# A change to a kernel

A Trainium2 kernel in Tile. Each change is traced through the code before it is run; then its result is given, and at the end why.

## The inputs

From the reference program:

~~~python
D_MODEL = 2048
BATCH = 1
SEQ = 256
DEPTH = 1
CHUNK = 64
N_META = 16
LEAD = 128
Q_BLOCK = 128
EPS = 1e-6
CONV_DIM = 512
CONV_W = 3
ML_HEADS = 4
ML_DK = 256
ML_DV = 256
ML_DIM = ML_HEADS * ML_DV
DA_HEADS = 4
DA_HD = 64
DA_VD = 2 * DA_HD
DA_DIM = DA_HEADS * DA_VD
D_FF = 5632
FFN_CONV_W = 3
N_BRANCH = 3
D_IN = 3 * CONV_DIM + 2 * ML_HEADS * ML_DK + 2 * ML_DIM + 2 * ML_HEADS + 4 * DA_HEADS * DA_HD + DA_DIM + N_BRANCH * D_MODEL
kernel_name = "hybrid_gated_conv_mlstm_diffattn_encoder"
_drawn_inputs = setup_inputs
def setup_inputs(seed: int = 0) -> dict:
    key = jax.random.key(seed)
    ks = jax.random.split(key, 24)
    nrm = lambda k, shape, s: jax.random.normal(k, shape, jnp.float32) * s
    b_if = jnp.stack([nrm(ks[5], (DEPTH, ML_HEADS), 0.1),
                      jnp.linspace(3.0, 6.0, ML_HEADS)[None, :] + nrm(ks[6], (DEPTH, ML_HEADS), 0.1)], axis=1)
    return {
        "x": nrm(ks[0], (BATCH, SEQ, D_MODEL), 1.0),
        "meta": nrm(ks[1], (N_META, D_MODEL), 1.0),
        "norm_mix": 1.0 + nrm(ks[2], (DEPTH, D_MODEL), 0.02),
        "w_in": nrm(ks[3], (DEPTH, D_MODEL, D_IN), D_MODEL ** -0.5),
        "conv_a": nrm(ks[4], (DEPTH, CONV_W, CONV_DIM), CONV_W ** -0.5),
        "b_if": b_if,
        "ml_norm": 1.0 + nrm(ks[7], (DEPTH, ML_DIM), 0.02),
        "da_lambda": nrm(ks[8], (DEPTH, 4, DA_HD), 0.1),
        "da_norm": 1.0 + nrm(ks[9], (DEPTH, DA_VD), 0.02),
        "w_br_a": nrm(ks[10], (DEPTH, CONV_DIM, D_MODEL), CONV_DIM ** -0.5),
        "w_br_m": nrm(ks[11], (DEPTH, ML_DIM, D_MODEL), ML_DIM ** -0.5),
        "w_br_d": nrm(ks[12], (DEPTH, DA_DIM, D_MODEL), DA_DIM ** -0.5),
        "w_out": nrm(ks[13], (DEPTH, D_MODEL, D_MODEL), D_MODEL ** -0.5),
        "norm_ffn": 1.0 + nrm(ks[14], (DEPTH, D_MODEL), 0.02),
        "w_up": nrm(ks[15], (DEPTH, D_MODEL, 2 * D_FF), D_MODEL ** -0.5),
        "conv_ffn": nrm(ks[16], (DEPTH, FFN_CONV_W, D_FF), FFN_CONV_W ** -0.5),
        "conv_ffn_b": nrm(ks[17], (DEPTH, D_FF), 0.02),
        "w_down": nrm(ks[18], (DEPTH, D_FF, D_MODEL), D_FF ** -0.5),
        "norm_f": 1.0 + nrm(ks[19], (D_MODEL,), 0.02),
    }
def setup_inputs(seed=0):
    import zlib
    import numpy as np
    out = dict(_drawn_inputs(seed))
    spreads = {}
    factors = {'ml_norm': 8.0, 'da_norm': 6.512, 'norm_ffn': 4.143, 'conv_ffn_b': 6.173, 'norm_f': 2.916}
    for name, (base, spread) in spreads.items():
        noise = np.random.default_rng([zlib.crc32(name.encode()), seed]).standard_normal(out[name].shape)
        drawn = base * np.exp(spread * noise) if base else spread * noise
        out[name] = __import__('jax').numpy.asarray(drawn.astype(out[name].dtype))
    for name, factor in factors.items():
        out[name] = (out[name] * factor).astype(out[name].dtype)
    return out
~~~

## The kernel

This version passes the check below.

~~~python
from collections import deque
from contextlib import ExitStack
import numpy as np
import concourse.bass as bass
import concourse.tile as tile
from concourse import mybir
from concourse._compat import with_exitstack
F32 = mybir.dt.float32
F32R = mybir.dt.float32r
AF = mybir.ActivationFunctionType
ALU = mybir.AluOpType
PSUM = bass.MemoryType.PSUM
P = 128
DM = 2048
KT = DM // P
NMETA = 16
SEQ = 256
TOK = NMETA + SEQ
SKIP = NMETA - 2
TQ = TOK - SKIP
NH = 4
FF = 5632
FT = FF // P
FG = 2
FGT = FT // FG
EPS = 1e-6
NEG = -1.0e30
LAM_INIT = 0.2
BLK = 8
HOLD = 9
HEAD, HCH = 3, 4
KTILES = [(0, 16), (16, 128), (144, 128)]
QTILES = [(14, 2, 16), (16, 128, 144), (144, 128, 272)]
ORIGIN = [15, 79, 207]
C_AX, C_AB, C_AC, C_Q, C_K, C_V, C_O = 0, 4, 8, 12, 20, 28, 36
COL_IF = 5632
COL_D = COL_IF + 2 * NH
def _const_layout():
    off, o = {}, 0
    for name, n in (
        ("mlm0", 17), ("mlm1", 145), ("mlm2", 273),
        ("dam0", 16), ("dam1", 144), ("dam2", 272),
        ("nt0_0", 17), ("nt1_0", 145), ("nt1_1", 145),
        ("nt2_0", 273), ("nt2_1", 273), ("nt2_2", 273),
        ("sel", NH * 128),
    ):
        off[name] = (o, n)
        o += n
    return off, o
COFF, CW = _const_layout()
def _constants():
    c = np.zeros((P, CW), np.float32)
    def put(name, a):
        o, n = COFF[name]
        c[: a.shape[0], o : o + n] = a
    for i, (q0, nq, nk) in enumerate(QTILES):
        t = q0 + np.arange(nq)[:, None]
        s = np.arange(nk)[None, :]
        put(f"mlm{i}", np.concatenate([np.zeros((nq, 1)), np.where(s <= t, 0.0, NEG)], 1).astype(np.float32))
        cid = lambda a: np.where(a < NMETA, 0, 1 + (a - NMETA) // 64)
        put(f"dam{i}", np.where(cid(s) <= cid(t), 0.0, NEG).astype(np.float32))
        for k, (k0, n) in enumerate(KTILES):
            if k0 >= nk:
                continue
            tt = k0 + np.arange(n)[:, None]
            ss = np.arange(-1, nk)[None, :]
            a = (tt <= ORIGIN[i]).astype(np.float32) - (tt <= ss).astype(np.float32)
            put(f"nt{i}_{k}", a)
    sel = np.zeros((NH, NH, 128), np.float32)
    for h in range(NH):
        sel[h, h] = 1.0
    put("sel", sel.reshape(NH, -1))
    return c
VEC = {}
VW = 0
for _n, _w in (("g_mix", KT), ("g_ffn", KT), ("g_f", KT), ("conv_a", 12), ("ml_norm", 8), ("da_norm", 1),
               ("conv_f", 3 * FT), ("conv_fb", FT), ("b_if", 8), ("lam", 256)):
    VEC[_n] = (VW, _w)
    VW += _w
def _blocks():
    jobs = _jobs()
    out = []
    head, jobs = jobs[:HEAD], jobs[HEAD:]
    for k in range(0, KT, HCH):
        for (name, c0), _, _ in head:
            out += [(name, i, c0) for i in range(k, k + HCH)]
    for (name, c0), k0, K in jobs:
        out += [(name, i, c0) for i in range(k0, k0 + K)]
    return out
def _jobs():
    jobs = []
    base_d = [("w_in", COL_D + i * 128) for i in range(12)]
    w = lambda i: ("w_in", i * 128)
    ga = lambda b, ct: ("w_in", COL_D + 1536 + b * DM + ct * 128)
    for h in range(NH):
        for part in range(3):
            jobs.append((base_d[part * 4 + h], 0, KT))
    for i in range(4):
        for c in (C_AX, C_AC, C_AB):
            jobs.append((w(c + i), 0, KT))
    for ct in range(KT):
        jobs.append((ga(0, ct), 0, KT))
        jobs.append((("w_br_a", ct * 128), 0, 4))
    for h in range(NH):
        for c in (C_Q, C_K, C_V, C_O):
            for j in range(2):
                jobs.append((w(c + 2 * h + j), 0, KT))
    for ct in range(KT):
        jobs.append((ga(2, ct), 0, KT))
        jobs.append((("w_br_d", ct * 128), 0, 4))
    for ct in range(KT):
        jobs.append((ga(1, ct), 0, KT))
        jobs.append((("w_br_m", ct * 128), 0, 8))
    for ct in range(KT):
        jobs.append((("w_out", ct * 128), 0, KT))
    for g in range(FG):
        for f in range(g * FGT, (g + 1) * FGT):
            jobs.append((("w_up", f * 128), 0, KT))
            jobs.append((("w_up", FF + f * 128), 0, KT))
        for ct in range(KT):
            jobs.append((("w_down", ct * 128), g * FGT, FGT))
    return jobs
NSLAB = -(-len(_blocks()) // BLK)
class Stream:
    def __init__(self, nc, pools, src, tick, ahead, nraw):
        self.nc, self.src, self.tick = nc, src, tick
        self.praw, self.psplit = pools
        self.ahead, self.nraw = ahead, nraw
        self.raw, self.part, self.after_load = {}, {}, {}
        self.nload = self.nsplit = self.n = 0
    def load_to(self, i):
        while self.nload < min(i, NSLAB):
            t = self.praw.tile([P, BLK * P], F32, tag="raw", name="w_raw")
            self.nc.sync.dma_start(t, self.src[self.nload])
            if self.nload in self.after_load:
                self.after_load[self.nload]()
            self.raw[self.nload] = t
            self.nload += 1
    def split_to(self, i):
        while self.nsplit < min(i, NSLAB):
            s = self.nsplit
            self.load_to(s + 1)
            raw = self.raw.pop(s)
            hi = self.psplit.tile([P, BLK * P], F32R, tag="hi", name="w_hi")
            lo = self.psplit.tile([P, BLK * P], F32R, tag="lo", name="w_lo")
            self.nc.scalar.copy(hi, raw)
            self.nc.vector.tensor_tensor(lo, raw, hi.bitcast(F32), op=ALU.subtract)
            self.part[s] = (hi, lo)
            self.nsplit += 1
            self.load_to(s + 1 + self.nraw)
    def block(self):
        s, j = divmod(self.n, BLK)
        self.n += 1
        if j == 0:
            self.split_to(s + 1 + self.ahead)
            self.part.pop(s - 1, None)
            self.tick()
        hi, lo = self.part[s]
        return hi[:, j * P : (j + 1) * P], lo[:, j * P : (j + 1) * P]
@with_exitstack
def encoder_layer_kernel(ctx: ExitStack, tc, xT, wst, wif, vecs, eye, consts, outT):
    nc = tc.nc
    V, S, G, T = nc.vector, nc.scalar, nc.gpsimd, nc.tensor
    base = ctx.enter_context(tc.tile_pool(name="base", bufs=1))
    praw = ctx.enter_context(tc.tile_pool(name="praw", bufs=5))
    psplit = ctx.enter_context(tc.tile_pool(name="psplit", bufs=4))
    small = ctx.enter_context(tc.tile_pool(name="small", bufs=6))
    work = ctx.enter_context(tc.tile_pool(name="work", bufs=2))
    psum = ctx.enter_context(tc.tile_pool(name="psum", bufs=8, space=PSUM))
    def bank():
        return psum.tile([P, 512], F32, tag="ps", name="ps")
    vec = base.tile([P, VW], F32, name="vec")
    ident = base.tile([P, P], F32, name="ident")
    ones = base.tile([P, P], F32, name="ones")
    V.memset(ones, 1.0)
    nhalf = base.tile([P, 4], F32, name="nhalf")
    V.memset(nhalf, -0.5)
    warm = base.tile([P, 1], F32, name="warm")
    S.activation(warm, ones[:, 0:1], AF.Copy, scale=ones[:, 0:1])
    def vs(name, i=0, n=1):
        o = VEC[name][0] + i
        return vec[:, o : o + n]
    deferred = deque()
    background = deque()
    NACT = 2
    hold = [HOLD]
    def tick():
        hold[0] -= 1
        while deferred and hold[0] < 0:
            deferred.popleft()()
        if background and hold[0] < 0:
            gens = [background[i] for i in range(min(NACT, len(background)))]
            g = gens[0]
            background.remove(g)
            try:
                next(g)
            except StopIteration:
                return
            background.insert(min(NACT - 1, len(background)), g)
    done = set()
    def mark(key, g):
        yield from g
        done.add(key)
    def drain(key=None):
        while background if key is None else key not in done:
            tick()
    stream = Stream(nc, (praw, psplit), wst, tick, ahead=3, nraw=5)
    def mm3(o, xh, xl, k, c0, c1, start, stop):
        wh, wl = stream.block()
        T.matmul(o, wh, xh[:, k, c0:c1], start=start, stop=False)
        T.matmul(o, wh, xl[:, k, c0:c1], start=False, stop=False)
        T.matmul(o, wl, xh[:, k, c0:c1], start=False, stop=stop)
    def proj(K, xh, xl, ks, c0, c1, evac):
        ps = bank()
        o = ps[:, : c1 - c0]
        for i in range(K):
            mm3(o, xh, xl, ks + i, c0, c1, i == 0, i == K - 1)
        deferred.append(lambda: evac(o))
    def split(hi, lo, src):
        S.copy(hi, src)
        V.tensor_tensor(lo, src, hi.bitcast(F32), op=ALU.subtract)
    def split_scaled(hi, lo, src, g):
        S.activation(hi, src, AF.Copy, scale=g)
        V.scalar_tensor_tensor(lo, src, g, hi.bitcast(F32), op0=ALU.mult, op1=ALU.subtract)
    def rstd_cols(acc, cols, out):
        ps = bank()
        n = len(cols)
        for j, (a, m) in enumerate(cols):
            T.matmul(ps[:m, j : j + 1], acc[:, a : a + m], ones[:, 0:1], start=True, stop=True)
        ms = small.tile([P, 4], F32, tag="ms", name="ms")
        V.memset(ms, 1.0)
        for j, (a, m) in enumerate(cols):
            V.tensor_scalar(ms[:m, j : j + 1], ps[:m, j : j + 1], 1.0 / DM, EPS, op0=ALU.mult, op1=ALU.add)
        G.tensor_tensor(out[:, :n], ms[:, :n], nhalf[:, :n], op=ALU.pow)
    def rstd_rows(cols, r, out):
        ps = bank()
        n = 0
        for j, (a, m) in enumerate(cols):
            dg = small.tile([P, P], F32, tag="dg", name="dg", bufs=2)
            V.tensor_scalar(dg[:m, :m], ident[:m, :m], r[:m, j : j + 1], None, op0=ALU.mult)
            T.matmul(ps[:, a : a + m], ones[:m, :], dg[:m, :m], start=True, stop=True)
            n = max(n, a + m)
        V.tensor_copy(out, ps[:, :n])
    x_sb = base.tile([P, KT, TOK], F32, tag="acc", name="x_sb")
    uh = base.tile([P, KT, TOK], F32R, tag="uh", name="uh")
    ul = base.tile([P, KT, TOK], F32R, tag="ul", name="ul")
    mstack = ExitStack()
    mixl = ExitStack()
    ymp = mstack.enter_context(tc.tile_pool(name="ymp", bufs=1))
    mix = mixl.enter_context(tc.tile_pool(name="mix", bufs=1))
    mwork = mixl.enter_context(tc.tile_pool(name="mwork", bufs=2))
    cst = mix.tile([P, CW], F32, name="cst")
    sqa = ymp.tile([P, HCH, TOK], F32, tag="y0", name="sqa")
    sq = ymp.tile([P, HCH, TOK], F32, tag="y1", name="sq")
    R = base.tile([P, TOK], F32, name="R")
    rcol = base.tile([P, 4], F32, name="rcol")
    def load_rest():
        nc.sync.dma_start(vec[:, KT:], vecs[:, KT:])
        nc.sync.dma_start(ident, eye)
    stream.after_load[8] = load_rest
    stream.after_load[12] = lambda: nc.sync.dma_start(cst, consts)
    nc.sync.dma_start(vec[:, :KT], vecs[:, :KT])
    for c in range(0, KT, HCH):
        for d in ((0, 2), (2, 4)) if c == 0 else ((0, HCH),):
            nc.sync.dma_start(x_sb[:, c + d[0] : c + d[1], :], xT[:, c + d[0] : c + d[1], :])
        stream.load_to((c + HCH) * HEAD // BLK)
        for k in range(c, c + HCH):
            split_scaled(uh[:, k, :], ul[:, k, :], x_sb[:, k, :], vs("g_mix", k))
        stream.split_to((c + HCH) * HEAD // BLK)
        xc = x_sb[:, c : c + HCH, :]
        if c == 0:
            G.tensor_tensor(sqa, xc, xc, op=ALU.mult)
        else:
            G.tensor_tensor(sq, xc, xc, op=ALU.mult)
            G.tensor_tensor(sqa, sqa, sq, op=ALU.add)
    G.tensor_tensor(sqa[:, 0:2, :], sqa[:, 0:2, :], sqa[:, 2:4, :], op=ALU.add)
    G.tensor_tensor(sqa[:, 0, :], sqa[:, 0, :], sqa[:, 1, :], op=ALU.add)
    def rows_gen():
        rstd_cols(sqa[:, 0, :], KTILES, rcol)
        rstd_rows(KTILES, rcol, R)
    deferred.append(rows_gen)
    def cc(name, rows=P, a=0, n=None):
        o, w = COFF[name]
        return cst[:rows, o + a : o + (w if n is None else a + n)]
    lamp = small.tile([P, 64], F32, tag="lamp", name="lamp", bufs=2)
    lam2 = mix.tile([P, 2], F32, name="lam2")
    nlam = mix.tile([P, 1], F32, name="nlam")
    dn = mix.tile([P, 1], F32, name="dn")
    def lam_setup():
        for j in range(2):
            V.scalar_tensor_tensor(lamp, vs("lam", 128 * j, 64), 1.0, vs("lam", 128 * j + 64, 64),
                                   op0=ALU.mult, op1=ALU.mult, accum_out=lam2[:, j : j + 1])
        S.activation(lam2, lam2, AF.Exp)
        V.tensor_tensor(nlam, lam2[:, 1:2], lam2[:, 0:1], op=ALU.subtract)
        V.tensor_scalar(nlam, nlam, LAM_INIT, None, op0=ALU.subtract)
        V.tensor_scalar(dn, vs("da_norm"), 1.0 - LAM_INIT, None, op0=ALU.mult)
    dqk = ymp.tile([P, NH, TQ + TOK], F32, tag="y0", name="dqk")
    dva = ymp.tile([P, NH, 3, P], F32, tag="y1", name="dva")
    dq = [dqk[:, h, :TQ] for h in range(NH)]
    dk = [dqk[:, h, TQ:] for h in range(NH)]
    dv = [dva[:, h] for h in range(NH)]
    ydh = mix.tile([P, NH, TQ], F32R, name="ydh")
    ydl = mix.tile([P, NH, TQ], F32R, name="ydl")
    def evac_scaled(dst, c0, c1):
        return lambda ps: V.tensor_tensor(dst, ps, R[:, c0:c1], op=ALU.mult)
    def transpose_keys(src, nk, nq, tag):
        ps = bank()
        dst = mwork.tile([P, 3, P], F32, tag=tag, name=tag)
        n = 0
        for j, (k0, m) in enumerate(KTILES):
            if k0 < nk:
                T.transpose(ps[:m, j * P : j * P + nq], src[:nq, k0 : k0 + m], ident[:nq, :nq])
                n += 1
        v3 = ps[:, 0 : 3 * P].rearrange("p (j q) -> p j q", j=3)
        V.tensor_copy(dst[:16, 0, :nq], v3[:16, 0, :nq])
        if n > 1:
            S.copy(dst[:, 1:n, :nq], v3[:, 1:n, :nq])
        return dst, n
    def to_tokens(src, dst):
        ps = bank()
        for j, (k0, m) in enumerate(KTILES):
            T.transpose(ps[:m, j * P : (j + 1) * P], src[:, k0 : k0 + m], ident)
        v3 = ps[:, 0 : 3 * P].rearrange("p (j q) -> p j q", j=3)
        V.tensor_copy(dst[:16, 0, :], v3[:16, 0, :])
        S.copy(dst[:, 1:3, :], v3[:, 1:3, :])
    def v_evac(dst):
        def f(ps):
            vt = mwork.tile([P, TOK], F32, tag="vt", name="vt")
            V.tensor_tensor(vt, ps, R, op=ALU.mult)
            def g():
                to_tokens(vt, dst)
                return
                yield
            background.appendleft(g())
        return f
    def diff_gen(h, i):
        q0, nq, nk = QTILES[i]
        a = q0 - SKIP
        mx = small.tile([P, 2], F32, tag="mx", name="mx")
        rs = small.tile([P, 2], F32, tag="rs", name="rs")
        pm = []
        for m in range(2):
            ps = bank()
            r = slice(64 * m, 64 * m + 64)
            T.matmul(ps[:nq, :nk], dq[h][r, a : a + nq], dk[h][r, :nk], start=True, stop=True)
            p = mwork.tile([P, TOK], F32, tag=f"p{m}", name=f"p{m}")
            V.tensor_tensor_reduce(p[:nq, :nk], ps[:nq, :nk], cc(f"dam{i}", nq), 1.0, NEG,
                                   op0=ALU.add, op1=ALU.max, accum_out=mx[:nq, m : m + 1])
            pm.append(p)
        V.tensor_scalar(mx[:nq], mx[:nq], -0.125, None, op0=ALU.mult)
        for m in range(2):
            S.activation(pm[m][:nq, :nk], pm[m][:nq, :nk], AF.Exp, bias=mx[:nq, m : m + 1], scale=0.125,
                         accum_out=rs[:nq, m : m + 1])
        V.reciprocal(rs[:nq], rs[:nq])
        V.tensor_tensor(rs[:nq, 1:2], rs[:nq, 1:2], nlam[:nq], op=ALU.mult)
        V.tensor_scalar(pm[0][:nq, :nk], pm[0][:nq, :nk], rs[:nq, 0:1], None, op0=ALU.mult)
        V.scalar_tensor_tensor(pm[0][:nq, :nk], pm[1][:nq, :nk], rs[:nq, 1:2], pm[0][:nq, :nk],
                               op0=ALU.mult, op1=ALU.add)
        yield
        aT, n = transpose_keys(pm[0], nk, nq, "aT")
        yield
        ps = bank()
        for j in range(n):
            m = KTILES[j][1]
            T.matmul(ps[:nq, :P], aT[:m, j, :nq], dv[h][:m, j, :], start=(j == 0), stop=(j == n - 1))
        o = mwork.tile([P, P], F32, tag="hs", name="o")
        os_ = mwork.tile([P, P], F32, tag="hsq", name="os")
        ss = small.tile([P, 2], F32, tag="ss", name="ss")
        S.copy(o[:nq], ps[:nq, :P])
        S.activation(os_[:nq], o[:nq], AF.Square, accum_out=ss[:nq, 0:1])
        V.tensor_scalar(ss[:nq, 1:2], ss[:nq, 0:1], 1.0 / P, EPS, op0=ALU.mult, op1=ALU.add)
        G.tensor_tensor(ss[:nq, 0:1], ss[:nq, 1:2], nhalf[:nq, 0:1], op=ALU.pow)
        V.tensor_scalar(os_[:nq], o[:nq], ss[:nq, 0:1], None, op0=ALU.mult)
        yield
        ps = bank()
        T.transpose(ps[:, :nq], os_[:nq, :], ident[:nq, :nq])
        split_scaled(ydh[:, h, a : a + nq], ydl[:, h, a : a + nq], ps[:, :nq], dn)
    def head_jobs(jobs):
        ps = [bank() for _ in jobs]
        for k0 in range(0, KT, HCH):
            for p, (c0, c1, _) in zip(ps, jobs):
                for k in range(k0, k0 + HCH):
                    mm3(p[:, : c1 - c0], uh, ul, k, c0, c1, k == 0, k == KT - 1)
        for p, (c0, c1, evac) in zip(ps, jobs):
            deferred.append(lambda p=p, c0=c0, c1=c1, evac=evac: evac(p[:, : c1 - c0]))
    def job16(c0, c1, evac):
        proj(KT, uh, ul, 0, c0, c1, evac)
    deferred.append(lam_setup)
    for h in range(NH):
        first3 = ((SKIP, TOK, evac_scaled(dq[h], SKIP, TOK)), (0, TOK, evac_scaled(dk[h], 0, TOK)),
                  (0, TOK, v_evac(dv[h])))
        if h == 0:
            head_jobs(first3)
        else:
            for j in first3:
                job16(*j)
        for i in (2, 1, 0):
            background.append(mark(("d", h, i), diff_gen(h, i)))
    yah = mix.tile([P, 4, TQ], F32R, tag="m0", name="yah")
    yal = mix.tile([P, 4, TQ], F32R, tag="m1", name="yal")
    NA = TQ + 2
    A0 = SKIP - 2
    for i in range(4):
        ax = mwork.tile([P, NA], F32, tag="ax", name="ax")
        pa = mwork.tile([P, NA], F32, tag="pa", name="pa")
        ya = mwork.tile([P, TQ], F32, tag="ya", name="ya")
        job16(A0, TOK, evac_scaled(ax, A0, TOK))
        def ac(ps, ax=ax, pa=pa, ya=ya, i=i):
            V.tensor_tensor(pa, ps, R[:, A0:TOK], op=ALU.mult)
            V.tensor_tensor(pa, pa, ax, op=ALU.mult)
            V.tensor_scalar(ya, pa[:, 0:TQ], vs("conv_a", i), None, op0=ALU.mult)
            for j in (1, 2):
                V.scalar_tensor_tensor(ya, pa[:, j : j + TQ], vs("conv_a", 4 * j + i), ya, op0=ALU.mult, op1=ALU.add)
        def ab(ps, ax=ax, ya=ya, i=i):
            V.tensor_tensor(ax[:, :TQ], ps, R[:, SKIP:TOK], op=ALU.mult)
            V.tensor_tensor(ya, ya, ax[:, :TQ], op=ALU.mult)
            split(yah[:, i, :], yal[:, i, :], ya)
        job16(A0, TOK, ac)
        job16(SKIP, TOK, ab)
    merged = base.tile([P, KT, TQ], F32, tag="acc", name="merged")
    def gate(ct, K, bh, bl, done):
        sg = work.tile([P, TQ], F32, tag="sg", name="sg")
        def ge(ps):
            V.tensor_tensor(sg, ps, R[:, SKIP:TOK], op=ALU.mult)
            S.activation(sg, sg, AF.Sigmoid)
        job16(SKIP, TOK, ge)
        proj(K, bh, bl, 0, 0, TQ, lambda ps: done(ct, sg, ps))
    def first(ct, sg, ps):
        V.tensor_tensor(merged[:, ct, :], ps, sg, op=ALU.mult)
    def second(ct, sg, ps):
        V.tensor_tensor(sg, ps, sg, op=ALU.mult)
        V.tensor_tensor(merged[:, ct, :], merged[:, ct, :], sg, op=ALU.add)
    for ct in range(KT):
        gate(ct, 4, yah, yal, first)
    wif_raw = mix.tile([P, KT, 8], F32, name="wif_raw")
    wifh = mix.tile([P, KT, 8], F32R, name="wifh")
    wifl = mix.tile([P, KT, 8], F32R, name="wifl")
    S.dma_start(wif_raw, wif)
    lif = mix.tile([P, 3, 8], F32, name="lif")
    crow = [mix.tile([NH, 1 + q[2]], F32, name=f"crow{i}") for i, q in enumerate(QTILES)]
    nb = mix.tile([P, 3, NH], F32, name="nb")
    def gates_gen():
        split(wifh, wifl, wif_raw)
        V.memset(lif, 0.0)
        yield
        ps = bank()
        for k in range(KT):
            T.matmul(ps[:8, :TOK], wifh[:, k, :], uh[:, k, :], start=(k == 0), stop=False)
            T.matmul(ps[:8, :TOK], wifh[:, k, :], ul[:, k, :], start=False, stop=False)
            T.matmul(ps[:8, :TOK], wifl[:, k, :], uh[:, k, :], start=False, stop=(k == KT - 1))
        lr = mwork.tile([8, TOK], F32, tag="vt", name="lr")
        V.tensor_tensor(lr, ps[:8, :TOK], R[:8, :], op=ALU.mult)
        yield
        ps = bank()
        for j, (k0, m) in enumerate(KTILES):
            T.transpose(ps[:m, 8 * j : 8 * j + 8], lr[:, k0 : k0 + m], ident[:8, :8])
            V.tensor_tensor(lif[:m, j, :], ps[:m, 8 * j : 8 * j + 8], vs("b_if", 0, 8)[:m], op=ALU.add)
        f = lif[:, :, 4:8]
        y = small.tile([P, 3, 4], F32, tag="lsy", name="lsy")
        z = small.tile([P, 3, 4], F32, tag="lsz", name="lsz")
        z2 = small.tile([P, 3, 4], F32, tag="lsz2", name="lsz2")
        V.tensor_scalar(z, f, -1.0, None, op0=ALU.mult)
        V.tensor_tensor(y, f, z, op=ALU.min)
        S.activation(y, y, AF.Exp)
        V.tensor_scalar(z, y, 2.0, None, op0=ALU.add)
        V.reciprocal(z, z)
        V.tensor_tensor(z, z, y, op=ALU.mult)
        V.tensor_tensor(z2, z, z, op=ALU.mult)
        V.tensor_scalar(y, z2, 1.0 / 17, 1.0 / 15, op0=ALU.mult, op1=ALU.add)
        for d in (13, 11, 9, 7, 5, 3, 1):
            V.tensor_tensor(y, y, z2, op=ALU.mult)
            V.tensor_scalar(y, y, 1.0 / d, None, op0=ALU.add)
        V.tensor_tensor(y, y, z, op=ALU.mult)
        V.tensor_scalar(f, f, 0.0, None, op0=ALU.min)
        V.scalar_tensor_tensor(f, y, -2.0, f, op0=ALU.mult, op1=ALU.add)
        yield
        for i, (q0, nq, nk) in enumerate(QTILES):
            ps = bank()
            kk = [j for j in range(3) if KTILES[j][0] < nk]
            for j in kk:
                m = KTILES[j][1]
                T.matmul(ps[:NH, : 1 + nk], lif[:m, j, 4:8], cc(f"nt{i}_{j}", m), start=(j == 0), stop=False)
            for j in kk:
                k0, m = KTILES[j]
                T.matmul(ps[:NH, 1 + k0 : 1 + k0 + m], lif[:m, j, 0:4], ident[:m, :m], start=False, stop=(j == kk[-1]))
            V.tensor_copy(crow[i], ps[:NH, : 1 + nk])
            ps = bank()
            for j in kk:
                m = KTILES[j][1]
                T.matmul(ps[:nq, :NH], cc(f"nt{i}_{j}", m, 1 + q0, nq), lif[:m, j, 4:8], start=(j == 0), stop=(j == kk[-1]))
            V.tensor_copy(nb[:nq, i, :], ps[:nq, :NH])
            yield
    qh, kh, vh, soh, ym = {}, {}, {}, {}, {}
    def ml_gen(h, i):
        q0, nq, nk = QTILES[i]
        a = q0 - SKIP
        st = small.tile([P, 8], F32, tag="st", name="st")
        nm, den, em, r, ss = (st[:nq, j : j + 1] for j in range(5))
        cps = bank()
        T.matmul(cps[:nq, : 1 + nk], cc("sel", NH, h * P, nq), crow[i], start=True, stop=True)
        qk = bank()
        for j in range(2):
            T.matmul(qk[:nq, :nk], qh[h][:, j, a : a + nq], kh[h][:, j, :nk], start=(j == 0), stop=(j == 1))
        w = mwork.tile([P, 1 + TOK], F32, tag="p0", name="w")
        V.tensor_tensor_reduce(w[:nq, : 1 + nk], cps[:nq, : 1 + nk], cc(f"mlm{i}", nq), 1.0, NEG,
                               op0=ALU.add, op1=ALU.max, accum_out=nm)
        V.tensor_scalar(nm, nm, -1.0, None, op0=ALU.mult)
        S.activation(w[:nq, 1 : 1 + nk], w[:nq, 1 : 1 + nk], AF.Exp, bias=nm)
        S.activation(em, nb[:nq, i, h : h + 1], AF.Exp, bias=nm)
        V.scalar_tensor_tensor(w[:nq, 1 : 1 + nk], qk[:nq, :nk], 1.0 / 16, w[:nq, 1 : 1 + nk],
                               op0=ALU.mult, op1=ALU.mult, accum_out=den)
        V.scalar_tensor_tensor(r, den, -1.0, den, op0=ALU.mult, op1=ALU.max)
        V.tensor_tensor(r, r, em, op=ALU.max)
        V.reciprocal(r, r)
        yield
        sT, n = transpose_keys(w[:, 1:], nk, nq, "aT")
        yield
        ps = bank()
        for j in range(n):
            m = KTILES[j][1]
            T.matmul(ps[:nq, :256], sT[:m, j, :nq], vh[h][:m, j, :], start=(j == 0), stop=(j == n - 1))
        hs = mwork.tile([P, 256], F32, tag="hs", name="hs")
        h2 = mwork.tile([P, 256], F32, tag="hsq", name="hsq")
        S.activation(hs[:nq], ps[:nq, :256], AF.Copy, scale=r)
        S.activation(h2[:nq], hs[:nq], AF.Square, accum_out=ss)
        V.tensor_scalar(em, ss, 1.0 / 256, EPS, op0=ALU.mult, op1=ALU.add)
        G.tensor_tensor(ss, em, nhalf[:nq, 0:1], op=ALU.pow)
        V.tensor_scalar(h2[:nq], hs[:nq], ss, None, op0=ALU.mult)
        yield
        ps = bank()
        for j in range(2):
            T.transpose(ps[:, j * P : j * P + nq], h2[:nq, j * P : (j + 1) * P], ident[:nq, :nq])
        y = mwork.tile([P, 2, P], F32, tag="p1", name="ymt")
        V.tensor_tensor(y[:, :, :nq], ps[:, 0:256].rearrange("p (j q) -> p j q", j=2)[:, :, :nq],
                        soh[h][:, :, a : a + nq], op=ALU.mult)
        if not ym:
            drain(("d", NH - 1, 0))
            ym["h"] = ymp.tile([P, 8, TQ], F32R, tag="y0", name="ymh")
            ym["l"] = ymp.tile([P, 8, TQ], F32R, tag="y1", name="yml")
        ymh, yml = ym["h"], ym["l"]
        split(ymh[:, 2 * h : 2 * h + 2, a : a + nq], yml[:, 2 * h : 2 * h + 2, a : a + nq], y[:, :, :nq])
    qk_sb = [(mix.tile([P, 4, TQ], F32, tag=f"m{2 * j}", name=f"qh{j}"),
              mix.tile([P, 4, TOK], F32, tag=f"m{2 * j + 1}", name=f"kh{j}")) for j in range(2)]
    background.append(gates_gen())
    for h in range(NH):
        if h > 1:
            drain(("m", h - 2, 0))
        qh[h], kh[h] = (t[:, 2 * (h % 2) : 2 * (h % 2) + 2, :] for t in qk_sb[h // 2])
        vh[h] = mix.tile([P, 3, 256], F32, tag="vh", name=f"vh{h}", bufs=2)
        soh[h] = mix.tile([P, 2, TQ], F32, tag="so", name=f"so{h}", bufs=2)
        for j in range(2):
            job16(SKIP, TOK, evac_scaled(qh[h][:, j, :], SKIP, TOK))
        for j in range(2):
            job16(0, TOK, evac_scaled(kh[h][:, j, :], 0, TOK))
        for j in range(2):
            job16(0, TOK, v_evac(vh[h][:, :, j * P : (j + 1) * P]))
        for j in range(2):
            def oe(ps, h=h, j=j):
                so = soh[h][:, j, :]
                V.tensor_tensor(so, ps, R[:, SKIP:TOK], op=ALU.mult)
                S.activation(so, so, AF.Sigmoid)
                V.tensor_scalar(so, so, vs("ml_norm", 2 * h + j), None, op0=ALU.mult)
            job16(SKIP, TOK, oe)
        for i in (2, 1, 0):
            deferred.append(lambda h=h, i=i: background.append(mark(("m", h, i), ml_gen(h, i))))
    for ct in range(KT):
        gate(ct, 4, ydh, ydl, second)
    tick()
    drain()
    mixl.close()
    mh_stack = mstack
    mhp = mh_stack.enter_context(tc.tile_pool(name="mhp", bufs=1))
    mh = mhp.tile([P, KT, TQ], F32R, name="mh")
    ml = mhp.tile([P, KT, TQ], F32R, name="ml")
    def third(ct, sg, ps):
        second(ct, sg, ps)
        split(mh[:, ct, :], ml[:, ct, :], merged[:, ct, :])
    for ct in range(KT):
        gate(ct, 8, ym["h"], ym["l"], third)
    tick()
    h2 = base.tile([P, KT, TQ], F32, tag="acc", name="h2")
    fh = base.tile([P, KT, TOK], F32R, tag="uh", name="fh")
    fl = base.tile([P, KT, TOK], F32R, tag="ul", name="fl")
    acc = base.tile([P, TQ], F32, name="acc2")
    R2 = base.tile([P, TQ], F32, name="R2")
    rc2 = base.tile([P, 4], F32, name="rc2")
    for ct in range(KT):
        xr = mhp.tile([P, TQ], F32, tag="xr", name="xr", bufs=3)
        nc.sync.dma_start(xr, xT[:, ct, SKIP:TOK])
        def oe(ps, ct=ct, xr=xr):
            h = h2[:, ct, :]
            V.tensor_tensor(h, ps, xr, op=ALU.add)
            split_scaled(fh[:, ct, :TQ], fl[:, ct, :TQ], h, vs("g_ffn", ct))
            if ct == 0:
                S.activation(acc, h, AF.Square)
            else:
                sq = mhp.tile([P, TQ], F32, tag="sq2", name="sq2", bufs=2)
                S.activation(sq, h, AF.Square)
                G.tensor_tensor(acc, acc, sq, op=ALU.add)
        proj(KT, mh, ml, 0, 0, TQ, oe)
    F_TILES = [(0, 128), (128, 128), (256, 2)]
    def r2():
        rstd_cols(acc, F_TILES, rc2)
        rstd_rows(F_TILES, rc2, R2)
    deferred.append(r2)
    while deferred:
        deferred.popleft()()
    mstack.close()
    actp = ctx.enter_context(tc.tile_pool(name="actp", bufs=1))
    fwork = ctx.enter_context(tc.tile_pool(name="fwork", bufs=2))
    A = {}
    def up_a(f, t):
        def e(ps):
            a = fwork.tile([P, TQ], F32, tag="fa", name="fa")
            V.tensor_tensor(a, ps, R2, op=ALU.mult)
            V.tensor_scalar(t, a[:, 2:TQ], vs("conv_f", 2 * FT + f), vs("conv_fb", f), op0=ALU.mult, op1=ALU.add)
            for j in (1, 0):
                V.scalar_tensor_tensor(t, a[:, j : j + SEQ], vs("conv_f", j * FT + f), t, op0=ALU.mult, op1=ALU.add)
            S.activation(t, t, AF.Gelu)
        return e
    def up_b(f, t):
        def e(ps):
            b = fwork.tile([P, SEQ], F32, tag="fb", name="fb")
            V.tensor_tensor(b, ps, R2[:, 2:TQ], op=ALU.mult)
            V.tensor_tensor(b, b, t, op=ALU.mult)
            split(A["h"][:, f % FGT, :], A["l"][:, f % FGT, :], b)
        return e
    last = []
    acc3 = base.tile([P, SEQ], F32, name="acc3")
    for g in range(FG):
        for f in range(g * FGT, (g + 1) * FGT):
            t = fwork.tile([P, SEQ], F32, tag="ft", name="ft")
            proj(KT, fh, fl, 0, 0, TQ, up_a(f, t))
            if f == g * FGT:
                A["h"] = actp.tile([P, FGT, SEQ], F32R, tag="ah", name="ah")
                A["l"] = actp.tile([P, FGT, SEQ], F32R, tag="al", name="al")
            proj(KT, fh, fl, 0, 2, TQ, up_b(f, t))
        def down(ct, g=g):
            def e(ps):
                h = h2[:, ct, 2:TQ]
                V.tensor_tensor(h, ps, h, op=ALU.add)
                if g < FG - 1:
                    return
                if ct == 0:
                    S.activation(acc3, h, AF.Square)
                else:
                    sq = fwork.tile([P, SEQ], F32, tag="sq2", name="sq2")
                    S.activation(sq, h, AF.Square)
                    if ct == KT - 1:
                        last.append(sq)
                    else:
                        G.tensor_tensor(acc3, acc3, sq, op=ALU.add)
                S.activation(h, h, AF.Copy, scale=vs("g_f", ct))
            return e
        for ct in range(KT):
            proj(FGT, A["h"], A["l"], 0, 0, SEQ, down(ct))
    while deferred:
        deferred.popleft()()
    rc3 = base.tile([P, 4], F32, name="rc3")
    ps = bank()
    for j in range(2):
        for a in (acc3, last[0]):
            T.matmul(ps[:, j : j + 1], a[:, j * P : (j + 1) * P], ones[:, 0:1], start=(a is acc3), stop=(a is not acc3))
    V.tensor_scalar(rc3[:, 2:4], ps[:, 0:2], 1.0 / DM, EPS, op0=ALU.mult, op1=ALU.add)
    G.tensor_tensor(rc3[:, 0:2], rc3[:, 2:4], nhalf[:, 0:2], op=ALU.pow)
    R3 = bank()
    for j in range(2):
        dg = small.tile([P, P], F32, tag="dg", name="dg", bufs=2)
        V.tensor_scalar(dg, ident, rc3[:, j : j + 1], None, op0=ALU.mult)
        T.matmul(R3[:, j * P : (j + 1) * P], ones, dg, start=True, stop=True)
    OC = 2
    for c in range(0, KT, OC):
        hv = h2[:, c : c + OC, 2:TQ]
        V.tensor_tensor(hv, hv, R3[:, :SEQ].unsqueeze(1).broadcast_to([P, OC, SEQ]), op=ALU.mult)
        (nc.sync, S)[c // OC % 2].dma_start(outT[:, c : c + OC, :], hv)
def kernel(**inputs):
    import concourse.bacc as _bacc
    import concourse.tile as _tile
    from concourse.bass_utils import run_bass_kernel_spmd as _run
    a = {k: np.asarray(v) for k, v in inputs.items()}
    f32 = np.float32
    x = np.concatenate([a["meta"], a["x"][0]], axis=0)
    xT = np.ascontiguousarray(x.T.reshape(KT, P, TOK).transpose(1, 0, 2))
    w = {"w_in": a["w_in"][0], "w_br_a": a["w_br_a"][0], "w_br_m": a["w_br_m"][0], "w_br_d": a["w_br_d"][0],
         "w_out": a["w_out"][0], "w_up": a["w_up"][0], "w_down": a["w_down"][0]}
    wst = np.zeros((NSLAB, P, BLK * P), f32)
    for b, (name, k, c0) in enumerate(_blocks()):
        s, j = divmod(b, BLK)
        wst[s, :, j * P : (j + 1) * P] = w[name][k * P : (k + 1) * P, c0 : c0 + P]
    wif = np.ascontiguousarray(w["w_in"][:, COL_IF : COL_IF + 8].reshape(KT, P, 8).transpose(1, 0, 2))
    cols = lambda v: v.reshape(-1, P).T
    conv = lambda v: np.concatenate([cols(v[j]) for j in range(3)], axis=1)
    rows = lambda v: np.broadcast_to(v.reshape(1, -1), (P, v.size))
    vecs = np.ascontiguousarray(np.concatenate([
        cols(a["norm_mix"][0]), cols(a["norm_ffn"][0]), cols(a["norm_f"]),
        conv(a["conv_a"][0]), cols(a["ml_norm"][0]), cols(a["da_norm"][0]),
        conv(a["conv_ffn"][0]), cols(a["conv_ffn_b"][0]),
        rows(a["b_if"][0]), rows(a["da_lambda"][0]),
    ], axis=1))
    nc = _bacc.Bacc("TRN2", target_bir_lowering=False, num_devices=1)
    arrays, args = {}, []
    for name, v in (("xT", xT), ("wst", wst), ("wif", wif), ("vecs", vecs), ("eye", np.eye(P, dtype=f32)), ("consts", _constants())):
        arrays[f"in_{name}"] = v
        args.append(nc.dram_tensor(f"in_{name}", v.shape, mybir.dt.from_np(v.dtype), kind="ExternalInput").ap())
    args.append(nc.dram_tensor("out_0", (P, KT, SEQ), F32, kind="ExternalOutput").ap())
    with _tile.TileContext(nc) as tc:
        encoder_layer_kernel(tc, *args)
    r = _run(nc, [arrays], core_ids=[0])
    o = np.asarray(r.results[0]["out_0"])
    return np.ascontiguousarray(o.transpose(2, 1, 0).reshape(1, SEQ, DM))
~~~

## The check

Each version is built for the chip and then run in the instruction-level simulator with its race detector on. The run must end, and the outputs must be finite and agree with the reference within bounds. A version can fail by a data race, a semaphore race, a deadlock, NaN or inf, wrong values, a read of memory that it has not written, or a refusal by the build. The simulator fills memory that was never written with NaN and refuses most reads of bytes that still belong to an earlier tile. Tile gives a tile its slot at its first write; tiles of one tag take their slots in the order in which the code first writes them, while other ready work may be reordered; a deadlock over slots is found when the kernel is built.

## Change 1, to the kernel above

~~~diff
--- before.py
+++ after.py
@@ -183,20 +183,24 @@
     deferred = deque()
     background = deque()
     NACT = 2
-    hold = [HOLD]
+    now = [0]
+    def later(fn, ticks=0):
+        deferred.append((now[0] + 1 + ticks, fn))
+    def flush(all=False):
+        while deferred and (all or deferred[0][0] <= now[0]):
+            deferred.popleft()[1]()
     def tick():
-        hold[0] -= 1
-        while deferred and hold[0] < 0:
-            deferred.popleft()()
-        if background and hold[0] < 0:
-            gens = [background[i] for i in range(min(NACT, len(background)))]
-            g = gens[0]
+        now[0] += 1
+        if background and now[0] > HOLD:
+            i = 0
+            g = background[i]
             background.remove(g)
             try:
                 next(g)
+                background.insert(min(NACT - 1, len(background)), g)
             except StopIteration:
-                return
-            background.insert(min(NACT - 1, len(background)), g)
+                pass
+        flush()
     done = set()
     def mark(key, g):
         yield from g
@@ -215,7 +219,7 @@
         o = ps[:, : c1 - c0]
         for i in range(K):
             mm3(o, xh, xl, ks + i, c0, c1, i == 0, i == K - 1)
-        deferred.append(lambda: evac(o))
+        later(lambda: evac(o))
     def split(hi, lo, src):
         S.copy(hi, src)
         V.tensor_tensor(lo, src, hi.bitcast(F32), op=ALU.subtract)
@@ -275,10 +279,8 @@
             G.tensor_tensor(sqa, sqa, sq, op=ALU.add)
     G.tensor_tensor(sqa[:, 0:2, :], sqa[:, 0:2, :], sqa[:, 2:4, :], op=ALU.add)
     G.tensor_tensor(sqa[:, 0, :], sqa[:, 0, :], sqa[:, 1, :], op=ALU.add)
-    def rows_gen():
-        rstd_cols(sqa[:, 0, :], KTILES, rcol)
-        rstd_rows(KTILES, rcol, R)
-    deferred.append(rows_gen)
+    later(lambda: rstd_cols(sqa[:, 0, :], KTILES, rcol), HOLD - 1)
+    later(lambda: rstd_rows(KTILES, rcol, R), HOLD)
     def cc(name, rows=P, a=0, n=None):
         o, w = COFF[name]
         return cst[:rows, o + a : o + (w if n is None else a + n)]
@@ -382,10 +384,10 @@
                 for k in range(k0, k0 + HCH):
                     mm3(p[:, : c1 - c0], uh, ul, k, c0, c1, k == 0, k == KT - 1)
         for p, (c0, c1, evac) in zip(ps, jobs):
-            deferred.append(lambda p=p, c0=c0, c1=c1, evac=evac: evac(p[:, : c1 - c0]))
+            later(lambda p=p, c0=c0, c1=c1, evac=evac: evac(p[:, : c1 - c0]))
     def job16(c0, c1, evac):
         proj(KT, uh, ul, 0, c0, c1, evac)
-    deferred.append(lam_setup)
+    later(lam_setup)
     for h in range(NH):
         first3 = ((SKIP, TOK, evac_scaled(dq[h], SKIP, TOK)), (0, TOK, evac_scaled(dk[h], 0, TOK)),
                   (0, TOK, v_evac(dv[h])))
@@ -395,7 +397,7 @@
             for j in first3:
                 job16(*j)
         for i in (2, 1, 0):
-            background.append(mark(("d", h, i), diff_gen(h, i)))
+            later(lambda h=h, i=i: background.append(mark(("d", h, i), diff_gen(h, i))))
     yah = mix.tile([P, 4, TQ], F32R, tag="m0", name="yah")
     yal = mix.tile([P, 4, TQ], F32R, tag="m1", name="yal")
     NA = TQ + 2
@@ -473,7 +475,8 @@
         V.tensor_tensor(y, y, z, op=ALU.mult)
         V.tensor_scalar(f, f, 0.0, None, op0=ALU.min)
         V.scalar_tensor_tensor(f, y, -2.0, f, op0=ALU.mult, op1=ALU.add)
-        yield
+        for _ in range(5):
+            yield
         for i, (q0, nq, nk) in enumerate(QTILES):
             ps = bank()
             kk = [j for j in range(3) if KTILES[j][0] < nk]
@@ -562,7 +565,7 @@
                 V.tensor_scalar(so, so, vs("ml_norm", 2 * h + j), None, op0=ALU.mult)
             job16(SKIP, TOK, oe)
         for i in (2, 1, 0):
-            deferred.append(lambda h=h, i=i: background.append(mark(("m", h, i), ml_gen(h, i))))
+            later(lambda h=h, i=i: background.append(mark(("m", h, i), ml_gen(h, i))))
     for ct in range(KT):
         gate(ct, 4, ydh, ydl, second)
     tick()
@@ -599,12 +602,9 @@
                 G.tensor_tensor(acc, acc, sq, op=ALU.add)
         proj(KT, mh, ml, 0, 0, TQ, oe)
     F_TILES = [(0, 128), (128, 128), (256, 2)]
-    def r2():
-        rstd_cols(acc, F_TILES, rc2)
-        rstd_rows(F_TILES, rc2, R2)
-    deferred.append(r2)
-    while deferred:
-        deferred.popleft()()
+    flush(True)
+    later(lambda: rstd_cols(acc, F_TILES, rc2), 1)
+    later(lambda: rstd_rows(F_TILES, rc2, R2), 3)
     mstack.close()
     actp = ctx.enter_context(tc.tile_pool(name="actp", bufs=1))
     fwork = ctx.enter_context(tc.tile_pool(name="fwork", bufs=2))
@@ -654,8 +654,7 @@
             return e
         for ct in range(KT):
             proj(FGT, A["h"], A["l"], 0, 0, SEQ, down(ct))
-    while deferred:
-        deferred.popleft()()
+    flush(True)
     rc3 = base.tile([P, 4], F32, name="rc3")
     ps = bank()
     for j in range(2):
~~~

### Trace

1. Hunks in diff order.
- `hold` becomes a counter `now`. `later(fn, ticks)` stores `(now+1+ticks, fn)`, and `flush` pops from the head while due. `tick` steps one background generator first, then flushes.
- `proj` and `head_jobs` queue evacuations with `later`. This touches tag `ps`, 8 banks.
- `rows_gen` is split: `rstd_cols` (`sqa`, `ms`, `rcol`) at `HOLD - 1`, `rstd_rows` (`dg`, `R`) at `HOLD`.
- `lam_setup` and the `diff_gen` appends go through `later`.
- `gates_gen` yields five times where it yielded once, before writing `crow` and `nb`.
- The `ml_gen` appends go through `later`.
- The `r2` pair runs at delays 1 and 3, after `flush(True)` and past `mstack.close()`.
- The last flush is `flush(True)`.

2. Does the queue keep program order? `flush` tests only `deferred[0]` and pops left, so it is FIFO: an early-due entry behind a late one waits. An evacuation queued at `now = n` is due at n+1, the next tick, as before. No direct `deferred.append` remains to push a bare function. The loop lambdas bind `h=h, i=i`, and no queued function calls `flush`.

3. Start. `block()` ticks at each slab start, so slab s gives `now = s+1`. The queue is cols (due 9), rows (due 10), `lam_setup` (due 1, but third in line). Head jobs use 48 blocks, ticks 1 to 6, and queue three evacuations due 7. The q job of h=1 takes ticks 7 and 8. Tick 9 runs `rstd_cols`. Tick 10 runs rows, `lam_setup`, the q/k/v evacuations, the three diff appends and the q evacuation of h=1. `R` is written before its first reader by FIFO. `nlam` and `dn` are written at tick 10, before any diff stage.

4. Can the banks run out there? At tick 10 the holders are three head results, q of h=1, k of h=1 in accumulation, and the rows bank: 6 of 8. At tick 9 the k job has called `bank()` but not written it, so the cols tile is first written ahead of it. Slots follow first writes, and the cols bank is freed by its `tensor_scalar` reads. No wait cycle forms.

5. `sqa` and `dqk` share `y0` with one slot. `sqa` is last read by the matmuls of `rstd_cols` at tick 9, and `dqk` is first written at tick 10. `ident` and the rest of `vec` come from `after_load[8]`. The start loop's `split_to(6)` loads up to slab 10, so they precede tick 9. `cst` comes with slab 12: at s=4 `split_to(8)` loads through 12, at tick 5. Diff stages start at tick 11.

6. Background runs before flush: can a generator read an operand whose evacuation is still queued? Diff appends now sit behind the q, k, v evacuations of their head. At tick 10 `v_evac` does `appendleft(g())` and then the diffs are appended: [g, d2, d1, d0]. Tick 11 runs `to_tokens`, so `dv` is filled two stages before use. Later heads append at ticks 13, 19 and 25 with the same order. The order is right for every head.

7. Do the five yields let an `ml_gen` read `crow` before it is written? With `NACT = 2` two generators alternate, so this has to be counted. The d jobs take 24 slabs, conv 24, and branch-a gates 16·20/8 = 40: `now = 88` when `gates_gen` is appended. The diff work is 12·4 + 4 = 52 steps from tick 11, ending near 62, so background is empty. Steps of `gates_gen`: 89 split, 90 matmuls, 91 first of five yields, 92 to 95 the others, 96, 97, 98 write `crow[0..2]` and `nb`, 99 ends. The h=0 jobs use ticks 89 to 104. The first `v_evac` of h=0 flushes at 99, after the step. `ml_gen(0, *)` is appended at 105 and first stepped at 106. The margin is seven ticks.

8. `lr` in tag `vt` (2 slots) is written at 90 and read at 91, and the next `vt` writers come at 99 and 101. `y`, `z`, `z2` live within one step. The spread yields hold no bank. Closed.

9. ML heads. ml(0) has 12 steps from 106, with tokens of h=1 at 116 and 118, ending at 119. h=1 jobs end at tick 120, so `drain(("m", 0, 0))` returns at once. ml(1) is appended at 121 and steps 122 to about 135; h=2 jobs end at 136. Order within a head: 2 and 1 alternate, 0 begins after both have ended and finishes last, so the key of 0 does cover `vh` and `soh` reuse. The `vh` tokens are stepped before their `ml_gen`, being at the left.

10. The nested `drain(("d", NH - 1, 0))` runs inside `next(g)` with `g` already removed; the key has been in `done` since about tick 62, so it does not tick. `ymh` and `yml` then replace `dqk` and `dva` after their last reads.

11. Slots of `mwork` at 2: the generators keep `p0`, `p1`, `aT`, `hsq` across a yield, at most two active. The insert index `min(NACT - 1, len(background))` is unchanged, and a `StopIteration` inserts nothing. Moving the flush to the end of `tick` adds no third holder. Closed.

12. Closing of `mixl`: `tick()` raises `now` to the last evacuation's due value and flushes it, then `drain()` empties background. The ml appends were flushed long before, so nothing queued touches `mix`. After the branch-m gates the same `tick()` runs `third` for ct=15 before `mh` is read.

13. FFN start. `flush(True)` runs every `oe`, so `acc`, `fh`, `fl` are complete in code and no `xr` or `sq2` use is left when `mstack.close()` runs. With `now = N`: cols due N+2, rows due N+4. The blocks so far are 192+192+320+512+320+384+256 = 2176 = 272 slabs, aligned. The first up proj takes N+1 and N+2, and cols runs at N+2. Its `up_a`, due N+3, sits behind rows. At N+4, within the second proj, rows writes `R2` and then `up_a` reads it. `up_b` comes at N+5. `acc`, `rc2`, `R2` are in `base`, unaffected by the close. Banks: two projs plus one.

14. Is `A["h"]` complete before the down matmuls? Up of one group is 44·16 = 704 blocks = 88 slabs, aligned, so the first down block ticks and flushes the last `up_b` before its matmul is emitted. Down is 16·22 = 352 blocks, 44 slabs, so group 1 starts aligned too, and no stale `up_b` can see the reassigned `A`. `flush(True)` before `rc3` runs the last down and fills `last`.

15. Operands: no new instruction, dtype or engine appears; `G.tensor_tensor` still has SBUF operands only, meeting the Trainium skill's PSUM page, under which GpSimd cannot touch PSUM. Arithmetic and accumulation order within each result are unchanged; only emission positions move.

16. Weighing. No fault was found. The riskiest access is `ml_gen`'s read of `crow[i]` and `nb` after the longer `gates_gen`. It is closed by the `later(...)` append of ml(0) at tick 105 against the last `crow` write at tick 98. Next is `R2` in `up_a`, closed by the head-only test `deferred[0][0] <= now[0]`. The forecast is a pass.

Verdict before the run: it passes the check (chance of passing: 93 in 100).

### Result

The version passed the check.

## Why change 1 passed

A near version read memory that it had not written, or went out of bounds:

~~~text
RuntimeError: Attempt to read data for sbuf tensor dqk_197 (id: 46) accessed memory that's potentially conflicting with
  - sqa_94 (line 257, id: 15)
~~~

From that version to this one:

~~~diff
--- before.py
+++ after.py
@@ -398,5 +398,5 @@
                 job16(*j)
         for i in (2, 1, 0):
-            background.append(mark(("d", h, i), diff_gen(h, i)))
+            later(lambda h=h, i=i: background.append(mark(("d", h, i), diff_gen(h, i))))
     yah = mix.tile([P, 4, TQ], F32R, tag="m0", name="yah")
     yal = mix.tile([P, 4, TQ], F32R, tag="m1", name="yal")
~~~

`tick()` now steps a background generator before it calls `flush()`. A generator is therefore safe only if the evacuations it reads were flushed on an earlier tick. The easiest place to break this is head 0.

Its q, k and v evacuations are queued at `now = 6` and due at 7. They wait in the queue behind `rstd_rows`, which is due at 10, because `flush` tests only `deferred[0]`. All of them are flushed at tick 10, after that tick's background step.

The line that keeps this right is `later(lambda h=h, i=i: background.append(mark(("d", h, i), diff_gen(h, i))))`. Its entries sit behind the evacuations in the same FIFO, so `background` is empty when tick 10 steps it. Tick 11 runs `to_tokens`, and the first `diff_gen` step comes at tick 12.

In the near version, `background.append(...)` filled the list at once. At tick 10, the first with `now[0] > HOLD`, `next(g)` emitted the matmul on `dq[0]` and `dk[0]` before `flush()` wrote them. `dqk` shares tag `y0`, one slot, with `sqa`. The message names exactly this pair: a read of `dqk` conflicting with `sqa`. The deciding rule comes from the code (step, then flush, with a head-only FIFO); the stale read is the checker's message.

The trace in hindsight. The forecast was right. Step 6 decided it: it asked whether background before flush could overtake a queued evacuation, and closed that with the appends queued behind q, k and v. Step 3 supplied the tick 10 pile-up.

Step 5 is false in "Diff stages start at tick 11": tick 11 runs `to_tokens`, as step 6 itself says, and the first diff stage is at tick 12. The conclusion there stands. Step 11 is false in listing `p1` among the tiles kept across a yield: `pm[1]` is last read before the first `yield` of `diff_gen`, and `y` in `ml_gen` is written and read in its last step. Of the tags that step 11 lists, only `p0`, `aT` and `hsq` are kept, so its conclusion also stands.

The other counts hold on recounting: 88 slabs before `gates_gen`, `crow[2]` at 98, ml(0) appended at 105, and 272 slabs before the FFN. Step 16 ranked `crow` and `R2` as riskiest, while the near version's fault lay at step 6's place. The pass settles those orders in the simulator; a chip run is not run.

To carry over. When a scheduler step is moved ahead of the flush of deferred writes, check for the first tick after the hold that every consumer is enqueued through the same FIFO, behind the writes that it reads.
